# A change to a kernel

A Trainium2 kernel in raw Bass. Each change is traced through the code before it is run; then its result is given, and at the end why.

## The inputs

From the reference program:

~~~python
D_MODEL = 1024
BATCH = 1
SEQ = 256
DEPTH = 2
CONV_WIDTH = 512
CONV_GROUPS = 8
CONV_K = 3
MLA_HEADS = 8
MLA_Q_LORA = 256
MLA_KV_LORA = 128
MLA_NOPE = 64
MLA_ROPE = 32
MLA_V = 64
MLA_QK = MLA_NOPE + MLA_ROPE
ROPE_THETA = 10000.0
DIL_PATTERNS = ((128, 1), (512, 4), (2048, 16))
DIL_GROUPS = len(DIL_PATTERNS)
DIL_HEADS = 8
DIL_HEAD_DIM = 64
DIL_WIDTH = DIL_HEADS * DIL_HEAD_DIM
N_BRANCH = 3
Q_BLOCK = 128
EPS = 1e-6
SPLIT_SIZES = ((CONV_WIDTH,) * 4
               + (MLA_Q_LORA, MLA_KV_LORA, MLA_ROPE, MLA_HEADS * MLA_V)
               + (DIL_GROUPS * DIL_WIDTH,) * 3 + (DIL_WIDTH,)
               + (N_BRANCH * D_MODEL,))
SPLIT_POINTS = tuple(int(v) for v in np.cumsum(SPLIT_SIZES)[:-1])
N_IN = int(sum(SPLIT_SIZES))
DEPTH_2 = 1
CTX_LEN = 256
GRID_W = 64
HEAD_DIM = 64
GQA_HEADS = 8
GQA_KV_HEADS = 2
GQA_GROUP = GQA_HEADS // GQA_KV_HEADS
DIFF_HEADS = 4
DIFF_V_DIM = 2 * HEAD_DIM
MIX_WIDTH = GQA_HEADS * HEAD_DIM + DIFF_HEADS * DIFF_V_DIM
def setup_inputs(seed=0):
    out = dict(first_inputs(seed))
    for name, value in second_inputs(seed + 1).items():
        if name != "x":
            out[name + "_2"] = value
    return out
def setup_inputs(seed=0):
    import zlib
    import numpy as np
    out = dict(_drawn_inputs(seed))
    spreads = {}
    factors = {'conv_b': 3.55,
     'q_a_norm_g': 8.0,
     'kv_a_norm_g': 8.0,
     'mla_q_norm_g': 7.841,
     'mla_k_norm_g': 7.309,
     'dil_q_norm_g': 8.0,
     'dil_k_norm_g': 6.934,
     'g_attn_2': 4.295,
     'gqa_q_norm_2': 8.0,
     'gqa_k_norm_2': 8.0,
     'diff_subln_2': 22.935,
     'b_router_2': 42.808,
     'b_in_2': 52.11,
     'b_out_2': 64.0,
     'g_ffn_2': 7.562}
    for name, (base, spread) in spreads.items():
        noise = np.random.default_rng([zlib.crc32(name.encode()), seed]).standard_normal(out[name].shape)
        drawn = base * np.exp(spread * noise) if base else spread * noise
        out[name] = jnp.asarray(drawn.astype(out[name].dtype))
    for name, factor in factors.items():
        out[name] = (out[name] * factor).astype(out[name].dtype)
    return out
~~~

## The kernel

This version passes the check below. Parts that the changes do not touch are left out, as marked.

~~~python
from contextlib import ExitStack
import concourse.bass as bass
from concourse import mybir
F32 = mybir.dt.float32
F32R = mybir.dt.float32r
I32 = mybir.dt.int32
ALU = mybir.AluOpType
ACT = mybir.ActivationFunctionType
AX = mybir.AxisListType
P = 128
T = 256
TT = T // P
D = 1024
DC = D // P
LAYERS = 2
EPS = 1e-6
W = 512
HALF = 64
MQK, MROPE, MHEADS = 96, 32, 8
GROUPS, DHEADS = 3, 8
NEXP = 32
TOPK = 4
SLOTS = 64
MAXJOBS = 16
MASKED = -1.0e30
LRING = 2
PARTS = 3
RING = 4
MRING = 6
TILE = 8 * W
COL_AB, COL_AC, COL_AX, COL_AZ, COL_LORA = 0, 512, 1024, 1536, 2048
COL_BZ, COL_DQ, COL_DK, COL_DV, COL_CZ, COL_GATE = 2464, 2976, 4512, 6048, 7584, 8096
N_IN = 11168
LORA = 416
# ... lines 35 to 40 stand in the diff
HEAD = len(UNITS)
LATENT = [("mq", None, (h, t)) for h in range(2) for t in range(TT)]
LATENT += [("mkv", None, (h, t)) for h in range(2) for t in range(TT)]
LONG = [("lora", ())] + [(kind, (g,)) for kind in ("dq", "dk", "dv") for g in range(GROUPS)]
LONG += [("z", (0,)), ("z", (1,))]
for n_, (kind, who) in enumerate(LONG):
    UNITS += [(kind, n_, (*who, t)) for t in range(TT)]
    if n_ >= 2 and LATENT:
        UNITS.append(LATENT.pop(0))
    if n_ in ADA_AFTER:
        UNITS.append(("ada", None, (ADA_AFTER[n_],)))
PREP = len(UNITS)
UNITS += [("ac", 12, (p,)) for p in range(2)]
UNITS += [("ax", 13, (p,)) for p in range(2)]
UNITS += [("gate", 14, (0, p)) for p in range(2)]
UNITS += [("ab", 15, (p,)) for p in range(2)]
UNITS += [("az", 16, (p,)) for p in range(2)]
UNITS += [("gate", 16 + n, (n, p)) for n in range(1, 6) for p in range(2)]
FILL = len(UNITS)
UNITS += [("merge", 22 + b, (p, b)) for b in range(3) for p in range(4)]
MERGED = len(UNITS)
UNITS += [("out", 25 + n, (n, p)) for n in range(2) for p in range(2)]
NU = len(UNITS)
NT = 28
SPLIT = [(x[1], u) for u, x in enumerate(UNITS) if x[0] in ("lora", "dq", "dk", "dv", "z", "ac", "ax", "ab",
                                                            "az", "gate", "out") and x[2][-1] == 0
         or x[0] == "merge" and x[2][0] == 0]
NQ = 4 * len(SPLIT)
QUARTER = {u: 4 * i for i, (_, u) in enumerate(SPLIT)}
NQ_PREP, NQ_FILL, NQ_MERGED = QUARTER[PREP], QUARTER[FILL], QUARTER[MERGED]
assert NQ % PARTS == 0
NUSED = 3 * (NQ - NQ_MERGED + NQ_FILL) // 4
BANKS = 4
SHORT = [u for u, x in enumerate(UNITS) if x[0] in ("mq", "mkv")]
ROWS = [u for u, x in enumerate(UNITS) if x[0] == "ada"]
BANK = [BANKS + (SHORT.index(u) + 1) % 2 if u in SHORT else BANKS + 2 if u in ROWS else
        (u - sum(v < u for v in SHORT + ROWS)) % BANKS for u in range(NU)]
PER_BANK = (NU - len(SHORT + ROWS)) // BANKS
assert (NU - len(SHORT + ROWS)) % BANKS == 0 and len(SHORT) % 2 == 0 and NT % LRING == 0
NORMED = [u for u, x in enumerate(UNITS) if x[0] in ("lora", "dq", "mq", "mkv", "dk")]
NN = len(NORMED)
MEANS = [[u] if UNITS[u][0] in ("mq", "mkv") else [u, u + 1] for u in NORMED
         if UNITS[u][0] in ("mq", "mkv") or UNITS[u][2][-1] == 0]
MEAN_OF = {u: i for i, us in enumerate(MEANS) for u in us}
NG = len(MEANS)
ZUNITS = [u for u, x in enumerate(UNITS) if x[0] in ("z", "az")]
TURN = {}
LONG_AT = [u for u in range(PREP) if u in QUARTER]
for n_, at_ in enumerate(LONG_AT):
    upto = LONG_AT[n_ + 1] if n_ + 1 < len(LONG_AT) else PREP
    made = [v for v in range(at_, upto) if v in NORMED]
    for i_, v_ in enumerate(made):
        TURN[LONG_AT[n_ + (1 if n_ == 0 else 2)], 4 - len(made) + i_] = v_
assert len(TURN) == len(NORMED) and [TURN[k] for k in sorted(TURN)] == NORMED
QN = 6
JOBS = [("mla", h) for h in range(0, MHEADS, 2)]
JOBS += [("dil", h, t) for h in range(0, DHEADS, 2) for t in range(TT)]
NJ = len(JOBS)
NMLA = MHEADS // 2
ROUNDS = []
# ... lines 101 to 108 left out
assert sum(QUARTERS) == NQ_FILL - NQ_PREP
assert all(QUARTERS[j + 1] >= len(ROUNDS[j]) for j in range(NJ))
DONE_IN = [[PREP + u for u in range(FILL - PREP)
            if sum(QUARTERS[:s]) < 4 * (u // 2) + 4 <= sum(QUARTERS[:s + 1])] for s in range(NJ + 1)]
assert PREP + 2 in DONE_IN[2] and PREP + 6 in DONE_IN[4] and PREP + 8 in DONE_IN[6]
# ... lines 114 to 116 left out
BUNITS = [("ka", 0, (t,)) for t in (2, 3, 0, 1)]
# ... lines 118 to 124 left out
BUNITS += [("ada", (7, 8, 11, 12)[n], (n,)) for n in range(4)]
# ... lines 126 to 144 left out
assert sum(BHALVES) == len(BFILLS) and sum(BHALVES[:NGQA + 1]) == 2 * (BADA - BFIRST)
assert all(BHALVES[j + 1] >= len(BROUNDS[j]) for j in range(NBJ))
BDONE_IN = [[u for u, part in BFILLS[sum(BHALVES[:s]):sum(BHALVES[:s + 1])] if part and u < BQKV]
            for s in range(NBJ + 1)]
BBANK = [BANKS - 1 if x[0] == "ada" else u % BANKS for u, x in enumerate(BUNITS)]
# ... lines 150 to 156 left out
PAIRS = NEXP // 2
PARKED, NPARK = PAIRS, 2
assert PARKED % 2 == 0
LAYER_PARAMS = dict(norm_g=DC, b_gate=3 * DC, conv_w=12, conv_b=4, q_a=2, kv_a=1, dil_q=3, dil_k=3,
                    mla_q=MQK, mla_k=MQK)
BLOCK_PARAMS = dict(b_ada=48, g_attn=DC, g_ffn=DC, g_final=DC, subln=1, gqa_q=HALF,
                    gqa_k=HALF, lam=4 * HALF, b_router=NEXP, w_router=DC * NEXP, slide=7 * 16 + P, low=DC)
CONSTS = dict(ident=P, cosm=2 * 32, sinm=2 * 32, mask=384, dist=GROUPS * 384, iota=2 * P,
              cosx=2 * 64, sinx=2 * 64, before=P, pick=2 * STACK, expert=3 * NEXP, start=3, job=MAXJOBS)
def places(widths):
    at, out = 0, {}
    for name, n in widths.items():
        out[name] = (at, n)
        at += n
    return out, at
LP, NLP = places(LAYER_PARAMS)
BP, NBP = places(BLOCK_PARAMS)
CP, NCP = places(CONSTS)
CHAINED = dict(layer=111, pair=2, job=2)
def slope(g, h):
    return 2.0 ** (-8.0 * (g * DHEADS + h + 1) / (GROUPS * DHEADS))
def build(nc, c_in, xT, ctxT, consts, layer_params, block_params, w_in, w_uq, w_ukv, w_out_a, w_out_b, w_out_c,
          w_o, w_ada, w_qkv, w_o2, e_in, eb_in, e_out, eb_out, out, sizes=None, debug=None):
    PER = sizes or CHAINED
    with ExitStack() as ctx:
        def sb(name, shape, dt=F32):
            return ctx.enter_context(nc.sbuf_tensor(name, shape, dt))
        def sem(name):
            return ctx.enter_context(nc.semaphore(name))
        with ExitStack() as before_block:
            def early(name, shape, dt):
                return before_block.enter_context(nc.sbuf_tensor(name, shape, dt))
            early("loaded_tiles", [P, LRING * TILE], F32)
            w_hi = early("w_hi", [P, PARTS, 2, W], F32R)
            w_lo = early("w_lo", [P, PARTS, 2, W], F32R)
            h_lo = early("h_lo", [P, DC, T], F32R)
        assert 2 * PARTS * 2 * W + DC * T <= (RING - LRING) * TILE
        ring = sb("ring", [P, MRING, TILE])
        cst = sb("cst", [P, NCP])
        ones = sb("ones", [P, P])[:]
        SILU_AT = 2 * STACK - 2
        silu = sb("silu", [P, DC * 32 + SILU_AT])
        silu_cols = silu[:, SILU_AT:SILU_AT + DC * 32].rearrange("p (c n) -> p c n", n=32)[:, :, 0:2]
        mod = sb("mod", [P, 48, 2])
        par = sb("par", [P, LAYERS * NLP])
        layer_now = [0]
        x = sb("x", [P, DC, T])
        with nc.sbuf_tensor("h_hi", [P, DC, T], F32R) as h_hi:
            pass
        with nc.sbuf_tensor("parked_tiles", [P, NPARK, TILE], F32) as park:
            pass
        h = sb("h", [P, DC, T])
        LATENT_AT = 3 * 16 + 2 * 16 + 3 * 768 + 2 * W + TT * MROPE + 24 * T + TT * 3 * W
        with ExitStack() as before_space:
            before_space.enter_context(nc.sbuf_tensor("before_latent", [P, LATENT_AT], F32))
            latent_r = before_space.enter_context(nc.sbuf_tensor("latent_r", [P, 2 * MHEADS, T], F32R))
        space = sb("space", [P, 20888])
        upper = ring[:, RING:MRING, :].rearrange("p s n -> p (s n)")
        gates = upper[:, 0:3 * DC * T].rearrange("p (c t) -> p c t", t=T)
        modrow = upper[:, 0:T]
# ... lines 217 to 222 stand in the diff
        square2 = upper[:, 7168:8192].rearrange("p (a n) -> p a n", a=2)
        top = [0]
        def take(*shape):
            n = 1
            for s in shape:
                n *= s
            v = space[:, top[0]:top[0] + n]
            top[0] += n
            if len(shape) == 2:
                return v.rearrange("p (a b) -> p a b", b=shape[1])
            if len(shape) == 3:
                return v.rearrange("p (a b c) -> p a b c", b=shape[1], c=shape[2])
            return v
        ssum = take(16)
        var = take(16)
        rs = take(16)
        varx, rsx = square[:, 0:T], square[:, T:2 * T]
        stat = take(2, 16)
        pair_probs = take(3 * 768)
        probs = pair_probs[:, 0:2 * 1024].rearrange("p (a n) -> p a n", a=2)
        turned = take(2, W)
        cvec = turned[:, 0, 0:2 * DC].rearrange("p (c b) -> p c b", b=2)
        rope = probs[:, 0, :].rearrange("p (a n) -> p a n", a=2)
        mc = probs[:, 0, P:P + 4 * MQK].rearrange("p (a n) -> p a n", a=4)
        cT = probs[:, 1, 0:3 * T].rearrange("p (a n) -> p a n", a=3)
        phase0 = top[0]
        kpe = take(TT, MROPE)
        dqT = take(12, T)
        dkT = take(12, T)
        dv = take(TT, 3 * W)
        assert top[0] == LATENT_AT
# ... lines 254 to 262 stand in the diff
              yC.rearrange("p c t -> p (c t)")[:, 0:W], yC.rearrange("p c t -> p (c t)")[:, W:2 * W],
              yB.rearrange("p c t -> p (c t)")[:, W:2 * W]]
        assert len(qn) == QN
        mtmp = square
        squares_x = merged_x = dv.rearrange("p a b -> p (a b)")[:, 0:DC * T].rearrange("p (c t) -> p c t", t=T)
        normed_x = dkT[:, 0:DC, :]
        assert top[0] <= 20888, top[0]
        top[0] = phase0
        ctx_x = take(DC, T)
        bsquare = take(W)
        kdup = take(2, 2 * HALF)
        lamt = take(2, HALF)
        assert DC * T + top[0] >= NPARK * TILE
        bpar = take(NBP)
        bvarx = take(T)
        brsx = take(T)
        assert top[0] <= phase0 + TT * MROPE + 24 * T
        routed = top[0]
        bqn = take(2, W)
        brope = take(2, W)
        hc = take(DC, T)
        sub_diag = hc[:, 4:8, :].rearrange("p c (t n) -> p (c t) n", t=TT)
        top_qa = top[0]
        qaT = take(4, T)
        kaT = take(2, 2 * T)
        bmodrow = space[:, top_qa:top_qa + W]
        qbT = take(4, T)
        kbT = take(4, 2 * T)
        ctx_squares = kbT.rearrange("p a t -> p (a t)").rearrange("p (c t) -> p c t", t=T)
        va = take(4, P)
        vb = take(4, W)
        mix = ctx_x
        gs = take(2, DC)
        lam = take(8)
        gained = dict(qa=(take(TT, HALF), take(TT, HALF)), ka=(take(TT, HALF), take(TT, HALF)))
        sub_var = take(8)
        sub_root = take(8)
        sub_rs = take(8)
        assert top[0] <= 20888, top[0]
        top[0] = routed
        hTM = take(TT, D)
        bin_sb = take(2 * D)
        xs = take(DC, P)
        onehot = take(2, SLOTS)
        sel = take(TT, P)
        selg = take(TT, 2 * P)
        spread = take(2, T)
        jt_at = top[0]
        glu = take(2, W)
        tanh_g = take(2, W)
        lin = take(2, W)
        bout = space[:, top[0]:top[0] + D]
        actT = take(2, W)
        ys = take(2, W)
        logits = take(TT, NEXP)
        best = take(TT, 8)
        fill = take(TT, 8)
        ext = take(TT, 40)
        left = take(TT, 40)
        chosen = take(TT, NEXP)
# ... lines 323 to 330 left out
        wr_gain, wr_shift = (space[:, jt_at + i * DC * NEXP:jt_at + (i + 1) * DC * NEXP].rearrange("p (c e) -> p c e", c=DC)
                             for i in range(2))
        spot = space[:, jt_at + 2 * DC * NEXP:jt_at + 2 * DC * NEXP + 2 * DC * DC].rearrange("p (c k) -> p c k", c=DC)
# ... lines 334 to 342 left out
        jt, jt2 = (space[:, jt_at + i * MAXJOBS * 96:jt_at + (i + 1) * MAXJOBS * 96].rearrange("p (a b) -> p a b", b=96)
# ... lines 344 to 348 left out
        assert top[0] <= 20888, top[0]
# ... lines 350 to 367 left out
        ada_landed = sem("ada_landed")
# ... lines 369 to 382 left out
        unit_done = sem("unit_done")
# ... lines 384 to 481 left out
        def raw_part(k):
            tl, u = SPLIT[k // 4]
            if UNITS[u][0] == "merge":
# ... lines 485 to 487 left out
        def split_part(w, k):
            if UNITS[SPLIT[k // 4][1]][0] == "merge":
# ... lines 490 to 515 left out
        def block_sync(sp):
# ... lines 517 to 521 left out
            sources += [(w_ada, (LAYERS * 4 + n) * W, W) for n in range(4)]
            for n, (src, a, width) in zip((0, 1, 2, 3, 4, 5, 6, 7, 8, 11, 12), sources):
                if n >= RING:
                    last = max(u for u, x_ in enumerate(BUNITS) if x_[1] == n - RING)
                    sp.wait_ge(unit_done, bdone(last))
                else:
                    if n < LRING:
                        sp.wait_ge(lo_done, split_count(LAYERS - 1, NQ - 1))
                    else:
                        sp.wait_ge(unit_done, done(LAYERS - 1, NU - 1))
# ... lines 532 to 539 left out
            def expert(e, m, first=0):
                we = e_in[bass.ds(e, 1)].rearrange("a k n -> (a k) n")
                wo = e_out[bass.ds(e, 1)].rearrange("a k n -> (a k) n")
                for j in range(first, MRING):
# ... lines 544 to 549 left out
                    sp.sem_inc(asked, 1)
# ... lines 551 to 556 left out
            sp.wait_ge(unit_done, bdone(BQKV - 1))
# ... lines 558 to 565 left out
            sp.wait_ge(unit_done, bdone(NBU - 1))
# ... lines 567 to 576 left out
            with sp.If(n_jobs > 0):
                with sp.Fori(0, n_jobs) as i:
                    e = sp.value_load(jobi[0:1, bass.ds(i, 1)], min_val=0, max_val=NEXP - 1)
# ... lines 580 to 584 left out
        def ada_rows(pe, b, w8, parts, place, places_all):
            for k in parts:
                for g in range(4):
                    c = 4 * k + g
                    at = 32 * c + SILU_AT - 2 * place
                    ins = pe.matmul(b[32 * g:32 * g + 32, :], silu[:, at:at + 32], w8[:, c, :],
                                    start=place == 0 and k == 0, stop=place == places_all - 1 and k == 1,
                                    tile_position=(0, 32 * g))
            return ins
# ... lines 594 to 599 left out
        def block_tensor(pe):
            pe.sem_inc(mused, 4)
            pe.sem_inc(scattered, 1)
# ... lines 603 to 613 left out
            def project(u, parts=(0, 1)):
                kind, _, who = BUNITS[u]
# ... lines 616 to 618 left out
                if kind == "ada":
                    ins = ada_rows(pe, b, w8, parts, who[0], 4)
                    if 1 in parts:
                        ins.then_inc(unit_done, 1)
                    return
                t = who[0]
# ... lines 625 to 634 left out
                if 1 in parts:
                    ins.then_inc(unit_done, 1)
# ... lines 637 to 652 left out
            def mixed_out(u, part, chunks=(0, 1)):
# ... lines 654 to 659 left out
                if part:
                    ins.then_inc(unit_done, 1)
# ... lines 662 to 787 left out
            def gather(q, dst):
                for i in range(4):
                    for t in range(TT):
                        ins = pe.matmul(dst[:, i * P:(i + 1) * P], hTM[:, t, (4 * q + i) * P:(4 * q + i + 1) * P],
# ... lines 792 to 923 left out
        def block_scalar(act):
# ... lines 925 to 927 left out
            for s, (dst, which) in enumerate(((h, 0), (hc, 1))):
                stream_root(s + 1, s)
                for c in range(DC):
                    act.wait_ge(bscaled, s * DC + c + 1)
                    act.activation(dst[:, c, :], dst[:, c, :], ACT.Identity,
                                   bias=mod[:, c, which:which + 1]).then_inc(bh_ready, 1)
            def evacuate_block(u):
                kind, _, who = BUNITS[u]
                b = bank[BBANK[u]]
                if kind in ("qa", "ka"):
                    n = BNORMED.index(u)
                    act.wait_ge(unit_done, bdone(u))
# ... lines 940 to 945 left out
                elif kind == "vb":
                    act.wait_ge(unit_done, bdone(u))
                    act.activation(vb[:, who[0], :], b[:, :], ACT.Copy).then_inc(bank_free[BBANK[u]], 1)
                elif kind == "ada" and u == BQKV - 1:
                    act.wait_ge(unit_done, bdone(u))
                    act.activation(bmodrow, b[:, :], ACT.Copy).then_inc(bank_free[BBANK[u]], 1)
            def unturn(u):
                kind, _, who = BUNITS[u]
                t = who[0]
# ... lines 955 to 957 left out
                dst = dict(qa=qaT, ka=kaT, qb=qbT, kb=kbT)[kind][:, 0:n, t * P:(t + 1) * P]
                act.activation(dst, v[:, 0:n, :], ACT.Copy,
# ... lines 960 to 1043 left out
            act.sem_inc(act_in, 1)
            act.sem_inc(spread_in, 1)
# ... lines 1046 to 1068 left out
        def block_vector(dve, link, steps, base):
# ... lines 1070 to 1076 left out
            DONE_ADA = LAYERS * 4 * ADAS
# ... lines 1078 to 1080 left out
            def scaled(dst, src, s):
# ... lines 1082 to 1087 left out
                dve.sem_inc(bvar, 1)
                dve.wait_ge(broot, s + 1)
                link(dve.reciprocal(brsx, brsx))
                for c in range(DC):
                    dve.scalar_tensor_tensor(out=dst[:, c, :], in0=src[:, c, :], scalar=gs[:, 0, c:c + 1], in1=brsx,
# ... lines 1093 to 1096 left out
            def rotate(v, cos, sin):
# ... lines 1098 to 1100 left out
                for hf in range(2):
                    dst, other = (x_.rearrange("p a (ax n) -> p a ax n", ax=2) for x_ in (r1, v))
                    ins = dve.tensor_tensor(dst[:, :, :, 16 * hf:16 * hf + 16], other[:, :, :, 16 - 16 * hf:32 - 16 * hf],
# ... lines 1104 to 1107 left out
            def evacuate_block(u):
                kind, _, who = BUNITS[u]
                b = bank[BBANK[u]]
                t = who[0]
                if kind in ("vb", "ada"):
# ... lines 1113 to 1118 left out
                if kind in ("qa", "ka"):
# ... lines 1120 to 1127 left out
                    dst = q if kind == "qa" else kdup.rearrange("p a b -> p (a b)")[:, 0:P]
                    dv_ = dst.rearrange("p (a b) -> p a b", b=HALF)
# ... lines 1130 to 1138 left out
                else:
                    dst = q
                    dve.wait_ge(unit_done, bdone(u))
                    dve.tensor_copy(q, b[:, :]).then_inc(bank_free[BBANK[u]], 1)
                    dve.wait_ge(bank_free[BBANK[u]], bfreed(u))
                if xt >= 0:
                    cos, sin = gained[kind] if kind in gained else (
                        c_(name).rearrange("p (t n) -> p t n", t=TT) for name in ("cosx", "sinx"))
                    rotate(dst.rearrange("p (a n) -> p a n", n=HALF), cos[:, xt, :], sin[:, xt, :])
# ... lines 1148 to 1153 left out
                dve.sem_inc(bqn_ready, 1)
# ... lines 1155 to 1191 left out
            dve.sem_inc(bvar, 1)
# ... lines 1193 to 1222 left out
            for u in range(BQKV, NBU):
                n, p = BUNITS[u][2]
                dve.wait_ge(unit_done, bdone(u))
# ... lines 1226 to 1262 left out
            def column(v, t, e):
                return v[:, t, bass.ds(e, 1)]
# ... lines 1265 to 1272 left out
            for s_ in (glu_free, lin_free, eout_free):
                dve.sem_inc(s_, 1)
            def onehots(hh, e):
                return dve.tensor_copy(onehot[:, hh, :], ident[:, bass.ds(e, 1)].broadcast_to([P, SLOTS]))
            def gates_of(hh, e, where):
                for t in range(TT):
                    quarters = selg[:, t, :].rearrange("p (a s) -> p a s", s=SLOTS)
                    dst = quarters[:, 0::3, :] if hh == 0 else quarters[:, 1:3, :]
                    ins = dve.tensor_scalar(dst, iota[:, 0:2 * SLOTS].rearrange("p (a s) -> p a s", s=SLOTS), where(t),
# ... lines 1282 to 1303 left out
            while s < 96:
                dst = cand[:, k % 2, :]
                dve.tensor_copy(dst[:, 0:s], src[:, 0:s])
                link(dve.tensor_tensor(dst[:, s:96], src[:, s:96], src[:, 0:96 - s], ALU.add))
                src, s, k = dst, 2 * s, k + 1
# ... lines 1309 to 1319 left out
            dve.sem_inc(table_ready, 1)
# ... lines 1321 to 1347 left out
            with dve.Fori(1, PAIRS) as i:
# ... lines 1349 to 1352 left out
                assert steps[0] == PER["pair"], steps[0]
            mark2 = mark + PAIRS * PER["pair"] + 1
            with dve.If(n_jobs > 0):
# ... lines 1356 to 1358 left out
                with dve.Fori(0, n_jobs) as i:
                    base[0] = i * PER["job"] + mark2
                    steps[0] = 0
                    e = dve.value_load(jobi[0:1, bass.ds(i, 1)], min_val=0, max_val=NEXP - 1)
                    dve.wait_ge(scattered, i + 1)
                    for t in range(TT):
                        ins = dve.tensor_tensor(posb[:, t, :], column(pos, t, e), jobs_[:, bass.ds(i, 1)], ALU.subtract)
                    link(ins)
                    onehots(0, e).then_inc(onehot_ready, 1)
                    gates_of(0, e, lambda t: posb[:, t, 0:1]).then_inc(selg_ready, 1)
                    for t in range(TT):
                        ins = dve.tensor_scalar(sel[:, t, 0:HALF], iota[:, 0:HALF], posb[:, t, 0:1], None, ALU.is_equal)
                    ins.then_inc(sel_ready, 1)
                    activate(i + NEXP, 0)
                    expert_rows(i + NEXP, 0)
                    dve.wait_ge(scattered, i + 2)
                    dve.memset(fill, 0.0)
                    assert steps[0] == PER["job"], steps[0]
            for c in range(DC):
                if c % 2 == 0:
                    dve.wait_ge(sum_ready, c // 2 + 1)
                ins = dve.scalar_tensor_tensor(out=x[:, c, :], in0=bank[c // 2][:, (c % 2) * T:(c % 2 + 1) * T],
                                               scalar=mod[:, GT2 + c, 0:1], in1=x[:, c, :], op0=ALU.mult, op1=ALU.add)
                if c % 2 == 1:
                    ins.then_inc(x_ready, 1)
            dve.wait_ge(scored, SCORE0 + S_FINAL + 1)
            dve.tensor_scalar(bvarx, score[:, 0:T], 1.0 / D, EPS, ALU.mult, ALU.add).then_inc(bvar, 1)
            dve.wait_ge(broot, 4)
            dve.reciprocal(brsx, brsx).then_inc(bh_ready, 1)
            dve.wait_ge(bh_ready, 2 * DC + 1)
            for c in range(DC):
                ins = dve.scalar_tensor_tensor(out=h[:, c, :], in0=x[:, c, :], scalar=b_("g_final", c, 1), in1=brsx,
                                               op0=ALU.mult, op1=ALU.mult)
                if c % 2 == 1:
                    ins.then_inc(final_ready, 1)
        def columns(weights, a, n):
            return weights[:, a:a + n].rearrange("(c p) n -> p c n", p=P)
        @block.sync
        def _(sp):
            sp.dma_start(turned[:, 0, 0:2 * DC], c_in).then_inc(c_loaded, 16)
            for half in range(2):
                sp.dma_start(x[:, 4 * half:4 * half + 4, :], xT[:, 4 * half:4 * half + 4, :]).then_inc(x_loaded[half], 16)
            sp.dma_start(par[:, :], layer_params.rearrange("p a n -> p (a n)")).then_inc(par_loaded, 16)
            def slot_free(l, n):
                m = (n - LRING) % NT
                if m == NT - 1:
                    m -= LRING
                layer = l - 1 if n < LRING else l
                split = [u for tl, u in SPLIT if tl == m]
                if split:
                    sp.wait_ge(lo_done, split_count(layer, QUARTER[split[0]] + 3))
                else:
                    sp.wait_ge(unit_done, done(layer, max(u for u, x_ in enumerate(UNITS) if x_[1] == m)))
                sp.sem_inc(asked, 1)
            def tile(l, n, dst, src):
                slot_free(l, n)
                sp.dma_start(dst, src).then_inc(landed[n % LRING], 16)
            def slot(n):
                return ring[:, n % LRING, :].rearrange("p (c n) -> p c n", c=DC)
            for l in range(LAYERS):
                wl = w_in[bass.ds(l, 1)].rearrange("a k n -> (a k) n")
                starts = [COL_LORA] + [a + g * W for a in (COL_DQ, COL_DK, COL_DV) for g in range(GROUPS)]
                starts += [COL_BZ, COL_CZ, COL_AC, COL_AX, COL_GATE, COL_AB, COL_AZ]
                starts += [COL_GATE + i * W for i in range(1, 6)]
                def ada_half(n, l):
                    if n:
                        sp.wait_ge(unit_done, done(l, UNITS.index(("ada", None, (n - 1,)))))
# ... lines 1426 to 1438 stand in the diff
                    if n == 0 and l == 0:
                        ada_half(0, 0)
                    if n == 1 and l == 0:
                        sp.dma_start(cst[:], consts).then_inc(loaded, 16)
                        latent_weights(0)
                for b, wb in enumerate((w_out_a, w_out_b, w_out_c)):
                    tile(l, 22 + b, ring[:, (22 + b) % LRING, :].rearrange("p (c n) -> p c n", c=4),
                         wb[bass.ds(l, 1)].rearrange("a (c p) n -> p (a c) n", p=P))
                wol = w_o[bass.ds(l, 1)].rearrange("a k n -> (a k) n")
                for n in range(2):
# ... lines 1449 to 1454 stand in the diff
            if debug == "layers":
                for b in range(BANKS):
                    sp.wait_ge(bank_free[b], LAYERS * PER_BANK + 1)
                sp.dma_start(out, x[:]).then_inc(stored, 16)
                sp.wait_ge(stored, 16)
            else:
                block_sync(sp)
        @block.tensor
        def _(pe):
            pe.sem_inc(unit_done, NU)
# ... lines 1465 to 1478 stand in the diff
                    for c in range(2):
                        ins = pe.matmul(b[:, 0:384], cT[:, c, t * P:(t + 1) * P],
                                        w_uq_sb[:, c, half * 384:(half + 1) * 384], start=c == 0, stop=c == 1)
                elif kind == "mkv":
                    half, t = who
                    ins = pe.matmul(b[:, :], cT[:, 2, t * P:(t + 1) * P], w_ukv_sb[:, half * W:(half + 1) * W],
                                    start=True, stop=True)
                else:
                    p, br = who
                    k = QUARTER[u - p] + p
                    pe.wait_ge(lo_done, split_count(l, k))
                    pe.wait_ge(y_ready, l * 3 + (2, 2, 3)[br])
                    hi, lo = split_part(w_hi, k), split_part(w_lo, k)
                    for i in range(2):
                        m = slice(i * P, (i + 1) * P)
                        for c in range(4):
                            for y_, w_ in ((y_hi, hi), (y_lo, hi), (y_hi, lo)):
# ... lines 1496 to 1502 stand in the diff
                if q == 0:
                    bank_left(l, u)
                    bank_left(l, u + 1)
                pe.wait_ge(lo_done, split_count(l, k))
                if kind in ("lora", "out"):
                    pe.wait_ge(hready, l * 8 + (0 if kind == "lora" else 4) + q + 1)
                n = LORA if kind == "lora" else W
                for who in range(2):
                    b = bank_of(u + who)
                    if kind in ("lora", "dq", "dk", "dv"):
                        t = slice(who * P, (who + 1) * P)
                        for i in range(2):
                            c = 2 * q + i
                            for x_, w_ in ((h_hi, w_hi), (h_hi, w_lo), (h_lo, w_hi)):
                                ins = pe.matmul(b[:, 0:n], x_[:, c, t], w_[:, k % PARTS, i, 0:n],
                                                start=c == 0 and x_ is h_hi and w_ is w_hi,
                                                stop=c == DC - 1 and x_ is h_lo)
                    else:
                        for half in range(2):
                            m = (2 * who + half) * P
                            for i in range(2):
                                c = 2 * q + i
                                for x_, w_ in ((h_hi, w_hi), (h_lo, w_hi), (h_hi, w_lo)):
                                    ins = pe.matmul(b[:, half * T:(half + 1) * T], w_[:, k % PARTS, i, m:m + P],
                                                    x_[:, c, :],
# ... lines 1528 to 1534 stand in the diff
                kind = UNITS[u][0]
                n = NORMED.index(u)
                pe.wait_ge(qn_ready, l * NN + n + 1)
                pe.wait_ge(flip_free, l * NTR + n + 1)
                src = qn[n % QN]
                if l == 0 and n == 0:
                    pe.wait_ge(loaded, 16)
                if kind == "lora":
                    blocks = [(P, src[:, i * P:(i + 1) * P]) for i in range(3)]
                elif kind in ("dq", "dk"):
                    blocks = [(P, src[:, i * P:(i + 1) * P]) for i in range(4)]
                else:
                    blocks = [(MQK, src[:, i * MQK:(i + 1) * MQK]) for i in range(4)]
                for i, (m, blk) in enumerate(blocks):
                    ins = pe.transpose(flip[0:m, i * P:(i + 1) * P], blk, ident)
                ins.then_inc(flipped, 1)
            taken = [0]
            def fill(l):
                quarter(l, PREP + 2 * (taken[0] // 4), taken[0] % 4)
                taken[0] += 1
            def scores(l, j, step):
                pe.wait_ge(score_free, l * NS + FIRST_STEP[j] + step + 2)
                job = JOBS[j]
                if job[0] == "mla":
                    for w in range(2):
                        q, k = mqT[0:MQK, job[1] + w, :], mkT[0:MQK, job[1] + w, :]
                        pe.matmul(score[:, w * W:w * W + P], q[:, 0:P], k[:, 0:P], start=True, stop=True)
                        ins = pe.matmul(score[:, w * W + P:w * W + P + T], q[:, P:T], k, start=True, stop=True)
                else:
                    _, hd, t = job
                    n = (t + 1) * P
                    groups = STEPS[j][step]
                    for g in groups:
                        for w in range(2):
                            rows = slice(HALF * w, HALF * w + HALF)
                            q = dqT[rows, g * 4 + hd // 2, t * P:(t + 1) * P]
                            k = dkT[rows, g * 4 + hd // 2, 0:n]
                            a = w * W + (g - groups[0]) * n
                            ins = pe.matmul(score[:, a:a + n], q, k, start=True, stop=True)
                ins.then_inc(scored, 1)
            def values(l, j):
                job = JOBS[j]
                hd = job[1]
                pr = probs_of(j)
                pe.wait_ge(probs_ready, l * NJ + j + 1)
                pe.wait_ge(mixed_free, l * NM + j + 2)
                for r, blocks in enumerate(ROUNDS[j]):
                    fr = first_flip(j) + r
                    pe.wait_ge(flip_free, l * NTR + fr + 1)
                    for i, (w, c) in enumerate(blocks):
                        ins = pe.transpose(flip[:, i * P:(i + 1) * P], pr[:, w, c * P:(c + 1) * P], ident)
                    ins.then_inc(flipped, 1)
                    fill(l)
                    pe.wait_ge(flip_free, l * NTR + fr + 2)
                    pt = turned[:, (FIRST_ROUND[j] + r) % 2, :]
                    for i, (w, c) in enumerate(blocks):
                        half = slice(HALF * w, HALF * w + HALF)
                        if job[0] == "mla":
                            a = (0, P, P)[c]
                            v = mv[:, (0, 0, 1)[c], (hd + w) * HALF:(hd + w + 1) * HALF]
# ... lines 1595 to 1617 left out
            for l in range(LAYERS):
# ... lines 1619 to 1622 left out
                for u in range(HEAD, PREP):
# ... lines 1624 to 1628 left out
                    elif u - 1 not in QUARTER:
                        if UNITS[u][0] == "mq" and UNITS[u][2] == (0, 0):
# ... lines 1631 to 1634 left out
                last = max(u for u in range(PREP) if BANK[u] == BANKS + 1)
                pe.wait_ge(free_of(last), freed(l, last))
                pe.wait_ge(rows_ready, l + 1)
                for j in range(NJ + 1):
# ... lines 1639 to 1644 left out
                    if j == 0:
                        last = max(u for u in range(PREP) if BANK[u] == BANKS)
                        pe.wait_ge(free_of(last), freed(l, last))
                        pe.wait_ge(mixed_free, l * NM + 1)
                        pick(pe, modrow, STACK).then_inc(mixed_done, 1)
# ... lines 1650 to 1660 left out
        def _(act):
            act.wait_ge(c_loaded, 16)
            act.sem_inc(flip_free, 1)
# ... lines 1664 to 1668 left out
            def squares_of_both(l, u, width):
                act.wait_ge(squares_used, l * NG + MEAN_OF[u] + 1)
                act.wait_ge(unit_done, done(l, u))
                act.activation(square2[:, 0, 0:width], bank_of(u)[:, 0:width], ACT.Square)
                act.wait_ge(unit_done, done(l, u + 1))
# ... lines 1674 to 1677 left out
            def unflip(l, n):
                kind, _, who = UNITS[NORMED[n]]
                act.wait_ge(flipped, l * NTR + n + 1)
                t = who[-1]
# ... lines 1682 to 1687 left out
                elif kind in ("dq", "dk"):
                    g = who[0]
                    dst = (dqT if kind == "dq" else dkT)[:, 4 * g:4 * g + 4, cols]
                    ins = act.activation(dst, v[:, 0:4, :], ACT.Copy,
                                         scale=l_("dil_q" if kind == "dq" else "dil_k", g, 1))
                else:
                    half = who[0]
                    dst = (mqT if kind == "mq" else mkT)[0:MQK, 4 * half:4 * half + 4, cols]
                    ins = act.activation(dst, v[0:MQK, 0:4, :], ACT.Copy,
                                         scale=MQK ** -0.5 if kind == "mq" else 1.0)
                ins.then_inc(flip_free, 1)
            def evacuate(l, u):
                kind, _, who = UNITS[u]
# ... lines 1701 to 1703 left out
                if kind == "ada":
                    if who[0] == STACK - 1:
                        act.wait_ge(unit_done, done(l, u))
                        act.activation(modrow, b, ACT.Copy).then_inc(rows_ready, 1)
                    return
                if kind == "mkv":
                    act.wait_ge(copied, l * 4 + [x for x in range(NU) if UNITS[x][0] == "mkv"].index(u) + 1)
# ... lines 1711 to 1713 left out
                if kind in ("lora", "dq", "dk"):
                    if who[-1] == 0:
# ... lines 1716 to 1718 left out
                act.wait_ge(unit_done, done(l, u))
# ... lines 1720 to 1722 left out
                elif kind == "dv":
                    g, t = who
# ... lines 1725 to 1730 left out
                elif kind == "gate":
                    n, p = who
# ... lines 1733 to 1758 left out
            def split_to(l, k_end):
                while split[0] < k_end:
# ... lines 1761 to 1763 left out
                    if NQ_FILL <= m < NQ_MERGED:
                        act.wait_ge(unit_done, done(layer, SPLIT[m // 4][1] + m % 4))
                    elif m % 4 == 3:
                        act.wait_ge(unit_done, done(layer, SPLIT[m // 4][1] + 1))
# ... lines 1768 to 1774 left out
            def round_branch(l, br):
# ... lines 1776 to 1780 left out
                else:
                    act.wait_ge(unit_done, done(l, FILL - 1))
                    act.wait_ge(mixed_free, l * NM + NM + 1)
                act.activation(y_hi[br], (conv, yB, yC)[br], ACT.Copy).then_inc(y_rounded, 1)
            def stream_high(l, n, src):
                piece = slice(2 * (n % 4), 2 * (n % 4) + 2)
                act.wait_ge(stream_ready, l * 8 + n + 1)
                if n == 6:
                    act.wait_ge(unit_done, done(l, MERGED - 1))
# ... lines 1790 to 1803 left out
            for l in range(LAYERS):
# ... lines 1805 to 1812 left out
                for u in range(HEAD, PREP):
# ... lines 1814 to 1858 left out
        def _(pool):
            pool.sem_inc(lo_done, NQ)
# ... lines 1861 to 1866 left out
        def _(dve):
# ... lines 1868 to 1874 left out
            for s in (score_free, mixed_free, squares_used, *bank_free):
                dve.sem_inc(s, 1)
# ... lines 1877 to 1888 left out
            dve.sem_inc(par_ready, 1)
            start = steps[0]
            steps[0] = 0
            def mean(dst, src, n):
                return dve.tensor_scalar(dst, src, 1.0 / n, EPS, ALU.mult, ALU.add)
# ... lines 1894 to 1910 left out
            def gained_tables():
                dve.wait_ge(bpar_loaded, 32)
                for kind, name in (("qa", "gqa_q"), ("ka", "gqa_k")):
# ... lines 1914 to 1917 left out
                    for hf in range(2):
                        dst, src = (x_.rearrange("p t (ax n) -> p t ax n", ax=2)[:, :, :, 16 * hf:16 * hf + 16]
                                    for x_ in (sin, c_("sinx").rearrange("p (t n) -> p t n", t=TT)))
                        other = g.rearrange("p (ax n) -> p ax n", ax=2)[:, :, 16 - 16 * hf:32 - 16 * hf]
                        ins = dve.tensor_tensor(dst, src, other.unsqueeze(1).broadcast_to([P, TT, 2, 16]), ALU.mult)
# ... lines 1923 to 1926 left out
            def normalize(l, u):
                kind, _, who = UNITS[u]
                n = NORMED.index(u)
                t = who[-1]
                b = bank_of(u)
                q = qn[n % QN]
                if kind == "mkv":
                    half = who[0]
                    dve.wait_ge(unit_done, done(l, u))
# ... lines 1936 to 1963 left out
                if kind == "lora":
# ... lines 1965 to 1969 left out
                    dve.sem_inc(qn_ready, 1)
                elif kind in ("dq", "dk"):
                    link(dve.tensor_tensor(heads(q, HALF), heads(b[:, :], HALF),
                                           rs[:, r:r + 8].unsqueeze(2).broadcast_to([P, 8, HALF]), ALU.mult))
                    dve.sem_inc(free_of(u), 1)
                    dve.sem_inc(qn_ready, 1)
                else:
# ... lines 1977 to 1979 left out
                    if kind == "mq":
                        dve.sem_inc(free_of(u), 1)
# ... lines 1982 to 1987 left out
            def evacuate(l, u):
                kind, _, who = UNITS[u]
                if kind in ("dv", "gate", "ada"):
# ... lines 1991 to 1996 left out
                p = who[0] if kind == "merge" else who[-1]
# ... lines 1998 to 2001 left out
                else:
                    dve.wait_ge(unit_done, done(l, u))
                if kind == "z":
                    dve.scalar_tensor_tensor(out=(yB, yC)[who[0]][:, pair, :], in0=heads(tanh_z, T), scalar=1.0,
# ... lines 2006 to 2024 left out
                elif kind == "merge":
                    br = who[1]
                    gsl = gates[:, DC * br + 2 * p:DC * br + 2 * p + 2, :]
                    total = heads((score[:, 0:W], score[:, W:2 * W], flip[:, :], mixed[:, :])[p], T)
                    dst = total if br == 0 else heads(mtmp, T)
                    dve.scalar_tensor_tensor(out=dst, in0=gsl, scalar=1.0, in1=both, op0=ALU.add,
# ... lines 2031 to 2035 left out
                    if br == 2:
                        dve.sem_inc(stream_ready, 1)
# ... lines 2038 to 2041 left out
                elif kind == "out":
                    c = 4 * who[0] + 2 * p
                    dve.scalar_tensor_tensor(out=x[:, c:c + 2, :], in0=both, scalar=0.5, in1=x[:, c:c + 2, :],
                                             op0=ALU.mult, op1=ALU.add).then_inc(free, 1)
            def convolve(l, p):
                u = UNITS.index(("ax", 13, (p,)))
# ... lines 2048 to 2101 left out
            def gated(l, j):
# ... lines 2103 to 2107 left out
                dst = y[:, job[1] // 2, cols]
                dve.scalar_tensor_tensor(out=dst, in0=mixed[:, 0:n], scalar=0.5, in1=dst,
                                         op0=ALU.mult, op1=ALU.mult).then_inc(mixed_free, 1)
            for l in range(LAYERS):
# ... lines 2112 to 2128 left out
                for u in range(PREP):
                    evacuate(l, u)
                for j in range(NJ + 1):
# ... lines 2132 to 2141 left out
                    else:
                        dve.wait_ge(mixed_done, l * NM + 1)
                        dve.tensor_copy(mod[:, l * 4 * ADAS:(l + 1) * 4 * ADAS, :].rearrange("p (s m) b -> p s m b", m=2),
                                        mixed[:, 0:8 * ADAS].rearrange("p (m s b) -> p s m b", m=2, b=2)
# ... lines 2146 to 2159 left out
                assert steps[0] == PER["layer"], steps[0]
# ... lines 2161 to 2164 left out
def constants():
# ... lines 2166 to 2187 left out
    out["pick"] = p[:, None] % 32 == np.arange(2 * STACK)[None, :]
# ... lines 2189 to 2251 left out
~~~

## The check

Each version is built for the chip and then run in the instruction-level simulator with its race detector on. The run must end, and the outputs must be finite and agree with the reference within bounds. A version can fail by a data race, a semaphore race, a deadlock, NaN or inf, wrong values, a read of memory that it has not written, or a refusal by the build. The simulator fills memory that was never written with NaN and refuses most reads of bytes that still belong to an earlier tile.

## Change 1, to the kernel above

~~~diff
--- before.py
+++ after.py
@@ -35,6 +35,7 @@
 N_QKV = 2304
 ADAS = 4
 STACK = 2 * ADAS
+EARLY = 5
 ADA_AFTER = {1: 1, 3: 2, 5: 3, 6: 4, 8: 5, 9: 6, 10: 7}
 ADA_LOAD = {2: 1, 4: 2, 6: 3, 8: 4, 9: 5, 11: 6, 12: 7}
 UNITS = [("ada", None, (0,))]
@@ -217,6 +218,7 @@
         w_uq_sb = upper[:, 4 * W:4 * W + 2 * 768].rearrange("p (c n) -> p c n", c=2)
         w_ukv_sb = upper[:, 4 * W + 2 * 768:4 * W + 2 * 768 + D]
         ada_sb = upper[:, 4608:4608 + DC * T].rearrange("p (c n) -> p c n", c=DC)
+        ada_early = [ada_sb, upper[:, 0:DC * T].rearrange("p (c n) -> p c n", c=DC)]
         conv = upper[:, 6144:7168].rearrange("p (c t) -> p c t", t=T)
         tanh_z = upper[:, 7168:7680]
         square = upper[:, 7680:8192]
@@ -254,9 +256,12 @@
         mqT = take(MHEADS, T)
         mkT = take(MHEADS, T)
         mv = take(TT, W)
+        yB_at = top[0]
         yB = take(4, T)
         yC = take(4, T)
         up = take(4, T + 2)
+        ada_early += [dqT[:, 0:DC, :], mqT, space[:, yB_at:yB_at + DC * T].rearrange("p (c n) -> p c n", c=DC)]
+        assert len(ada_early) == EARLY
         y_hi = [latent_r[:, 0:4, :], latent_r[:, 8:12, :], h_hi[:, 4:8, :]]
         y_lo = [latent_r[:, 4:8, :], latent_r[:, 12:16, :], h_lo[:, 4:8, :]]
         qn = [turned[:, 0, :], turned[:, 1, :], conv.rearrange("p c t -> p (c t)")[:, W:2 * W],
@@ -1426,13 +1431,15 @@
                     elif l:
                         sp.wait_ge(free_of(MERGED - 1), freed(l - 1, MERGED - 1))
                     sp.sem_inc(asked, 1)
-                    sp.dma_start(ada_sb, w_ada[:, bass.ds(l * 4 * W + n * T, T)].rearrange("(c p) n -> p c n", p=P)
+                    ada_load(n, l, ada_sb)
+                def ada_load(n, l, dst):
+                    sp.dma_start(dst, w_ada[:, bass.ds(l * 4 * W + n * T, T)].rearrange("(c p) n -> p c n", p=P)
                                  ).then_inc(ada_landed, 16)
                 def latent_weights(l):
                     sp.dma_start(w_uq_sb, w_uq[bass.ds(l, 1)].rearrange("a (c p) n -> p (a c) n", p=P)).then_inc(uq_loaded, 16)
                     sp.dma_start(w_ukv_sb, w_ukv[bass.ds(l, 1)].rearrange("a p n -> p (a n)")).then_inc(uq_loaded, 16)
                 for n, a in enumerate(starts):
-                    if n in ADA_LOAD:
+                    if n in ADA_LOAD and (l == 0 or ADA_LOAD[n] >= EARLY):
                         ada_half(ADA_LOAD[n], l)
                     width = W if n else LORA
                     tile(l, n, slot(n)[:, :, 0:width], columns(wl, a, width))
@@ -1449,6 +1456,8 @@
                     tile(l, 25 + n, slot(25 + n), columns(wol, n * W, W))
                 if l + 1 < LAYERS:
                     ada_half(0, l + 1)
+                    for n in range(1, EARLY):
+                        ada_load(n, l + 1, ada_early[n])
                     latent_weights(l + 1)
                 slot_free(l, NT - 1)
                 sp.sem_inc(landed[(NT - 1) % LRING], 16)
@@ -1465,14 +1474,23 @@
             pe.sem_inc(quarter_used, NUSED)
             def bank_left(l, u):
                 pe.wait_ge(free_of(u), freed(l, u) - 1)
+            def units_done(l, u):
+                early = l and u + 1 < PREP and UNITS[u + 1][0] == "ada" and 0 < UNITS[u + 1][2][0] < EARLY
+                return 2 if early else 1
             def unit(l, u):
                 kind, tl, who = UNITS[u]
                 b = bank_of(u)
                 if kind != "ada":
                     bank_left(l, u)
+                if kind == "ada" and l and 0 < who[0] < EARLY:
+                    return
                 if kind == "ada":
-                    pe.wait_ge(ada_landed, l * (32 * ADAS) + 16 * (who[0] + 1))
+                    landed_by = EARLY if l and who[0] == 0 else who[0] + 1
+                    pe.wait_ge(ada_landed, l * (32 * ADAS) + 16 * landed_by)
                     ins = ada_rows(pe, b, ada_sb, (0, 1), who[0], STACK)
+                    if l and who[0] == 0:
+                        for n in range(1, EARLY):
+                            ins = ada_rows(pe, b, ada_early[n], (0, 1), n, STACK)
                 elif kind == "mq":
                     half, t = who
                     pe.wait_ge(uq_loaded, l * 32 + 32)
@@ -1496,7 +1514,7 @@
                                 ins = pe.matmul(b[:, i * T:(i + 1) * T], w_[:, c, m], y_[br][:, c, :],
                                                 start=c == 0 and i == 0 and y_ is y_hi and w_ is hi,
                                                 stop=c == 3 and w_ is lo, skip_group_check=True)
-                ins.then_inc(unit_done, 1)
+                ins.then_inc(unit_done, units_done(l, u))
             def quarter(l, u, q):
                 kind = UNITS[u][0]
                 k = QUARTER[u] + q
@@ -1528,7 +1546,7 @@
                                                     start=c == 0 and half == 0 and x_ is h_hi and w_ is w_hi,
                                                     stop=c == DC - 1 and w_ is w_lo, skip_group_check=True)
                     if q == 3:
-                        ins.then_inc(unit_done, 1)
+                        ins.then_inc(unit_done, units_done(l, u + who))
                 if q < 3:
                     ins.then_inc(quarter_used, 1)
             def turn(l, u):
~~~

### Trace

1. Hunks in order.
   - `EARLY = 5` is a constant.
   - `ada_early` starts as `ada_sb` and `upper[:, 0:DC * T]`.
   - `yB_at` is recorded. `ada_early` gains `dqT[:, 0:DC, :]`, `mqT` and the `yB`+`yC` span, five entries in all.
   - In the sync block, `ada_half` is split into waits plus `ada_load`. The `ADA_LOAD` test skips halves 1–4 when l is 1. After `ada_half(0, l + 1)` four loads go out on `ada_landed`.
   - In the tensor block, `units_done` returns 1 or 2. `unit` skips ada 1–4 of layer 1, and ada 0 waits for five loads and runs five `ada_rows`.
   - Two `then_inc(unit_done, ...)` calls, in `unit` and `quarter`, take `units_done`.

2. Shapes. `ada_sb` is 8 x 256. `upper[:, 0:2048]` is rearranged to 8 x 256, `dqT[:, 0:8, :]` is 8 x 256, and `mqT` is `take(8, T)`. The yB span is 4*256 + 4*256 = 2048 words, because `yC` is taken right after `yB`. The assert sees 2 + 3 = 5. All entries are F32 SBUF, like `ada_sb`, so DMA and TensorE may use them. No space is taken.

3. Python scope. `ada_half` calls `ada_load`, which is defined just below it in the same scope, before any call. The first call is `ada_half(0, 0)` inside `for n, a in enumerate(starts)`. The name is bound, and `l` is passed as an argument. This is sound.

4. Does a load land on bytes still read in layer 0? The guard is `sp.wait_ge(free_of(MERGED - 1), freed(l - 1, MERGED - 1))` in `ada_half(0, 1)`. The four loads stand behind it on the same sync queue, so they are issued after that wait.
   - `upper[:, 0:2048]` holds gates chunks 0–7, branch 0. Merge units run b outer and p inner, so MERGED-1 is (3, 2). Branch 0's `gsl` reads precede it on VectorE, and VectorE executes in queue order. Its neighbours do not overlap: `w_uq_sb` is 2048–3584, `w_ukv_sb` 3584–4608, `ada_sb` 4608–6656.
   - `dqT[:, 0:8]` is read by `scores` on TensorE, whose matmuls complete in order before the merges.
   - `mqT` begins at LATENT_AT, the same offset as `latent_r`, so it is `y_hi[0]` and `y_lo[0]`. Its last readers are the merge matmuls of branch 0, finished when (3, 2) is freed.
   - `yB` and `yC` feed the rounding into `y_hi`. The printed merge waits `y_ready` at `l * 3 + (2, 2, 3)[br]` before reading them, so the last merges come after the rounding. The low-part instructions are left out; `y_ready` is their printed completion point.

5. Does anything in the tail of layer 0 or the start of layer 1 write these bytes while the loads wait to be read? `merged_x` and `squares_x` lie in `dv`, `normed_x` in `dkT[:, 0:DC]`, `varx` and `rsx` in `square` (7680 up), and the merge totals in PSUM. None of them is in `dqT`, `mqT`, `yB`, `yC` or upper 0–2048. `ctx_x` does overlay `dqT`, but it belongs to the phase after both layers, since layer 1 itself needs `dqT`.

6. Which layer-1 writers reuse the bytes after ada 0? `qn` includes `yC` (both halves) and the second half of `yB`, written in normalization once projections are done. `dqT` and `mqT` are written by `unflip` after `flipped`, which comes from TensorE turns. `modrow` is written after `act.wait_ge(unit_done, done(l, u))` for ada 7. The z evacuation waits `unit_done`, and gate units come later still. Ada 0 is UNITS[0] of the layer, so every one of these chains passes through a later TensorE instruction. The Trainium skill says matmuls start and complete in program order, so the early reads are finished by then. The exact head loop is left out; the unit-number count of `unit_done` fixes ada 0 first.

7. Is the landing wait sound with five DMAs on one semaphore? The Trainium skill's DMA page warns that two DMAs in flight on one semaphore can fill each other's count, so a threshold between them is unsafe. In layer 0 each half waits for the previous ada unit, giving 16, 32, ..., 128. In layer 1, ada 0 waits 128 + 16 * 5 = 208, which needs the full 16 of all thirteen loads to date. Can load 5 help reach 208? `ada_half(5, 1)` waits for unit ada 4's done count, which follows ada 0. So no. Then ada 5 waits 128 + 96 = 224, ada 6 waits 240, and ada 7 waits 256, the total of 16 loads. The counts agree.

8. Layer-1 loads: `ADA_LOAD` is {2:1, 4:2, 6:3, 8:4, 9:5, 11:6, 12:7}, so only n = 9, 11, 12 act. At n = 9 the sync queue waits for ada 4, which stands after LONG entry 6, whose tile was issued earlier. There is no cycle. `ada_sb` is overwritten only after ada 0 has read it. Four `asked` increments vanish; no wait on `asked` is printed, though one in the left-out lines would be unseen.

9. `unit_done` in layer 1, by hand. ADA_AFTER puts ada 1 after n_ = 1, where no LATENT unit is inserted (n_ >= 2 is required), so the predecessor is dq0 t = 1. That comes from `quarter` with q = 3 and who = 1: `units_done(l, u + 1)` sees the ada next and returns 2. For who = 0 the next unit is t = 1, so 1. Ada 2, 3 and 4 follow n_ = 3, 5, 6, each directly after a LATENT mq/mkv unit, and `unit` adds 2 there. Eight LATENT units serve n_ = 2 to 9, so one exists in each place. After n_ = 8, ada 5 is not below EARLY, so 1. Ada 0 is followed by lora, so 1. The layer total stays NU.

10. Can the jump release a waiter too soon? The extra count stands for an ada unit whose matmuls already ran at ada 0, and it arrives with its predecessor's completion. Waiters on the predecessor see one more than needed. All increments of `unit_done` come from TensorE in order, so no different increment meets a wait.

11. Is a matmul increment of 2 legal? The Trainium skill's overview lists compute semaphores as incrementing by 1, against 16 for DMA. The printed code puts larger amounts on TensorE through `pe.sem_inc(unit_done, NU)`, but through a separate instruction. Whether the builder accepts 2 on a matmul is not printed; this remains a residual risk rather than a shown refusal.

12. PSUM accumulation. `ada_rows` sets start only for place 0 and k = 0, once per 32-row quadrant, and stop only at place 7. Running places 0–4 at once gives the same sum: clear per quadrant, then accumulate. Places 5–7 join later into the same bank, BANKS + 2 for every ada. Each start clears only the quadrants it writes, so the four column groups do not disturb each other. The first write into the bank occurs at the same place in the stream as before, and the four additional places follow it on the same engine; there is no new cross-engine access. The weights still match: place n picks `silu` offset `- 2 * n` and `ada_early[n]`, loaded from columns `n * T`.

13. Weighing. Data, landing counts, unit counts and accumulation all close on printed lines. The riskiest access is the early DMA into `mqT` and `yB`/`yC` while layer 0 is still in its out units; the `free_of(MERGED - 1)` wait ahead of it on the sync queue closes it. What remains is the increment of 2 and any unseen use of `asked`. The forecast is that the version passes.

Verdict before the run: it passes the check (chance of passing: 85 in 100).

### Result

The version passed the check. It also gave the right result on a Trainium2 chip.

## Why change 1 passed

A near version failed with a semaphore race:

~~~text
SemaphoreRace: Activation (I-8735) waits for semaphore $122 unit_done >= 157, which can be met by PE (I-3611) (incremented it to 156), PE (I-3617) (incremented it to 157) and also by PE (I-3611) (incremented it to 156), PE (I-3623) (incremented it to 158): on hardware the wait may pass after either.
~~~

From that version to this one:

~~~diff
--- before.py
+++ after.py
@@ -1475,4 +1475,7 @@
             def bank_left(l, u):
                 pe.wait_ge(free_of(u), freed(l, u) - 1)
+            def units_done(l, u):
+                early = l and u + 1 < PREP and UNITS[u + 1][0] == "ada" and 0 < UNITS[u + 1][2][0] < EARLY
+                return 2 if early else 1
             def unit(l, u):
                 kind, tl, who = UNITS[u]
@@ -1481,5 +1484,4 @@
                     bank_left(l, u)
                 if kind == "ada" and l and 0 < who[0] < EARLY:
-                    pe.sem_inc(unit_done, 1)
                     return
                 if kind == "ada":
@@ -1513,5 +1515,5 @@
                                                 start=c == 0 and i == 0 and y_ is y_hi and w_ is hi,
                                                 stop=c == 3 and w_ is lo, skip_group_check=True)
-                ins.then_inc(unit_done, 1)
+                ins.then_inc(unit_done, units_done(l, u))
             def quarter(l, u, q):
                 kind = UNITS[u][0]
@@ -1545,5 +1547,5 @@
                                                     stop=c == DC - 1 and w_ is w_lo, skip_group_check=True)
                     if q == 3:
-                        ins.then_inc(unit_done, 1)
+                        ins.then_inc(unit_done, units_done(l, u + who))
                 if q < 3:
                     ins.then_inc(quarter_used, 1)
~~~

The likeliest break is the count for the four skipped ada units of layer 1. The total must stay NU, yet a standalone increment would not be tied to any matmul.

NU recounts to 76. If `done` follows the unit order from `pe.sem_inc(unit_done, NU)` (its definition is left out), layer 0 ends at 152. Layer 1 then gives ada 0 153, lora 154 and 155, the two dq units of group 0 156 and 157, ada 1 158. So PE I-3617 is likely the last matmul of the second dq unit, and I-3623 the near version's `pe.sem_inc(unit_done, 1)`.

The PSUM page gives the rule: the sequencer waits only for earlier instructions to be dispatched, while an increment attached to a matmul fires on completion. The message says the same: 157 may be met after I-3623 without I-3617, so Activation could read an unfinished bank.

Here the skipped unit only returns. Its count rides on its predecessor's last matmul, through `ins.then_inc(unit_done, units_done(l, u + who))` or `units_done(l, u)`. One completion goes from 156 to 158, so it alone meets 157. Matmuls complete in program order, so later counts stay ordered.

The trace in hindsight. The forecast was right. Steps 9 and 10 decided it: the extra count "arrives with its predecessor's completion", and the layer total stays NU.

Step 10's closing reason, "All increments of `unit_done` come from TensorE in order", is too weak: in the near version they also came from PE, and it raced. Attachment to the matmul is what orders them here.

The pass settles step 11's doubt: the build and the chip run accept 2 on a matmul, although the overview page lists 1 for compute semaphores. It also settles step 8's doubt over `asked`, as far as the check goes. Steps 4 and 6 rested partly on left-out lines (the rounding, the head loop).

To carry over. When a TensorE unit is skipped but its semaphore count must remain, check that the replacement increment is attached to a matmul, or is otherwise ordered after the preceding matmul's increment or after the wait: a standalone increment with neither order can fire while the preceding matmul is still in flight, and so meet that matmul's wait.
